# A change to a kernel

A Trainium2 kernel in raw Bass for eight cores. Each change is traced through the code before it is run; then its result is given, and at the end why.

## The inputs

From the reference program:

~~~python
D_MODEL = 1024
BATCH = 4
SEQ = 4096
DEPTH = 1
N_META = 16
CONV_WIDTH = D_MODEL
CONV_KERNEL = 31
POOL_WIDTH = D_MODEL
POOL_WINDOWS = (2, 4, 8, 16)
N_POOL_GROUPS = len(POOL_WINDOWS)
POOL_GROUP_DIM = POOL_WIDTH // N_POOL_GROUPS
N_BRANCHES = 2
D_FF = int(math.ceil(8 * D_MODEL / 3 / 256) * 256)
D_IN = 2 * CONV_WIDTH + POOL_WIDTH + N_BRANCHES * D_MODEL
RMS_EPS = 1e-6
LN_EPS = 1e-5
kernel_name = "hybrid_conv_pool_gated_encoder_block"
def setup_inputs(seed: int = 0) -> dict:
    key = jax.random.key(seed)
    ks = jax.random.split(key, 24)
    f32 = jnp.float32
    L, D = DEPTH, D_MODEL
    def nrm(k, shape, fan_in):
        return jax.random.normal(k, shape, f32) * (fan_in ** -0.5)
    def gain(k, shape):
        return 1.0 + 0.05 * jax.random.normal(k, shape, f32)
    return {
        "x": jax.random.normal(ks[0], (BATCH, SEQ, D), f32),
        "meta_tokens": jax.random.normal(ks[1], (N_META, D), f32),
        "g_mix": gain(ks[2], (L, D)),
        "w_in": nrm(ks[3], (L, D, D_IN), D),
        "b_gate": 0.02 * jax.random.normal(ks[4], (L, N_BRANCHES * D), f32),
        "w_dw": nrm(ks[5], (L, CONV_KERNEL, CONV_WIDTH), CONV_KERNEL),
        "b_dw": 0.02 * jax.random.normal(ks[6], (L, CONV_WIDTH), f32),
        "ln_g": gain(ks[7], (L, CONV_WIDTH)),
        "ln_b": 0.02 * jax.random.normal(ks[8], (L, CONV_WIDTH), f32),
        "w_conv_out": nrm(ks[9], (L, CONV_WIDTH, D), CONV_WIDTH),
        "w_pool": nrm(ks[10], (L, N_POOL_GROUPS, POOL_GROUP_DIM, POOL_GROUP_DIM), POOL_GROUP_DIM),
        "pool_scale": gain(ks[11], (L, POOL_WIDTH)),
        "w_pool_out": nrm(ks[12], (L, POOL_WIDTH, D), POOL_WIDTH),
        "w_o": nrm(ks[13], (L, D, D), D),
        "g_ffn": gain(ks[14], (L, D)),
        "w_ffn_gate": nrm(ks[15], (L, D, D_FF), D),
        "w_ffn_up": nrm(ks[16], (L, D, D_FF), D),
        "w_ffn_down": nrm(ks[17], (L, D_FF, D), D_FF),
        "g_final": gain(ks[18], (D,)),
    }
~~~

## The kernel

This version passes the check below.

~~~python
import collections
import numpy as np
import ml_dtypes
import concourse.bass as bass
import concourse.mybir as mybir
from concourse.bass_utils import run_bass_kernel_spmd
F32 = mybir.dt.float32
BF16 = mybir.dt.bfloat16
ALU = mybir.AluOpType
AF = mybir.ActivationFunctionType
D = 1024
KC = 8
SEQ = 4096
BATCH = 4
NMETA = 16
DFF = 2816
NFC = DFF // 128
NCORES = 8
TOK = 2048
TT = 512
NB = TOK // TT
HALO = 15
NPC = 5
PW = 416
EXT = NPC * PW
HE = EXT // 2
HP = PW // 2
NG = 16
KW = 31
WINS = (2, 4, 8, 16)
RMS_EPS = 1e-6
LN_EPS = 1e-5
NSLOT = 9
PIECES = ((0, 160), (160, 256), (416, 320), (736, 416), (1152, 448), (1600, 480))
NX = len(PIECES)
RW = TOK // 2 + 12
RWP = 1040
THIRDS = ((0, 672), (672, 672), (1344, 704))
S_W = 720
GRAN = 32
QSTRIDE = 1 << 22
PSUM_BASE = 1 << 21
(PC_BGA, PC_BGB, PC_PSC, PC_GMIX, PC_GFFN, PC_GFIN) = range(0, 48, 8)
PC_BDW, PC_LNG, PC_LNB = 48, 64, 80
PC_COLS = 96
class Prod:
    def __init__(self, sem):
        self.sem = sem
        self.count = 0
class Rec(Prod):
    def __init__(self, name, sem, is_pe=False):
        super().__init__(sem)
        self.name = name
        self.is_pe = is_pe
        self.ops = []
        self.waited = {}
class Sched:
    def __init__(self):
        self.bases = {}
        self.lw = {}
        self.rd = {}
        self.gcache = {}
    def gran(self, ap):
        name = ap.tensor.name
        if name not in self.bases:
            return ()
        key = (name, ap.offset, tuple(ap.ap), str(ap.dtype))
        g = self.gcache.get(key)
        if g is not None:
            return g
        base, row = self.bases[name]
        esz = mybir.dt.size(ap.dtype)
        prow, pcnt = [int(v) for v in list(ap.ap)[0]]
        p0 = (int(ap.offset) * esz) // row
        off = (int(ap.offset) * esz) % row
        pstep = max(1, prow * esz // row)
        quads = range(p0 // 32, (p0 + (pcnt - 1) * pstep) // 32 + 1)
        dims = [(int(s), int(c)) for (s, c) in list(ap.ap)[1:]] or [(1, 1)]
        ls, lc = dims[-1]
        span = ((lc - 1) * abs(ls) + 1) * esz
        offs = [off]
        for (s, c) in dims[:-1]:
            if s == 0 or c == 1:
                continue
            offs = [o + i * s * esz for o in offs for i in range(c)]
        gs = set()
        for o in offs:
            lo = (base + o) // GRAN
            hi = (base + o + span - 1) // GRAN + 1
            for q in quads:
                gs.update(range(lo + q * QSTRIDE, hi + q * QSTRIDE))
        g = frozenset(gs)
        self.gcache[key] = g
        return g
    def _deps(self, rg, wg, prod, val):
        deps = {}
        def upd(p, v):
            if deps.get(p, 0) < v:
                deps[p] = v
        lw, rd = self.lw, self.rd
        for g in rg:
            w = lw.get(g)
            if w is not None:
                upd(*w)
        for g in wg:
            w = lw.get(g)
            if w is not None:
                upd(*w)
            r = rd.get(g)
            if r:
                for p, v in r.items():
                    upd(p, v)
        for g in rg:
            r = rd.get(g)
            if r is None:
                rd[g] = {prod: val}
            else:
                r[prod] = val
        for g in wg:
            lw[g] = (prod, val)
            rd[g] = None
        return deps
    def _waits(self, rec, deps):
        for p, v in deps.items():
            if p is rec:
                if rec.is_pe:
                    continue
                assert v <= rec.count, "self-dependency on unsignaled op"
            if rec.waited.get(p, 0) >= v:
                continue
            rec.waited[p] = v
            rec.ops.append(("wait", p.sem, v))
    def _sets(self, reads, writes, xr, xw):
        rg = set(xr)
        for a in reads:
            rg.update(self.gran(a))
        wg = set(xw)
        for a in writes:
            wg.update(self.gran(a))
        return rg, wg
    def op(self, rec, fn, reads, writes, signal=True):
        rg, wg = self._sets(reads, writes, (), ())
        deps = self._deps(rg, wg, rec, rec.count + 1)
        self._waits(rec, deps)
        rec.ops.append(("ins", fn, signal))
        if signal:
            rec.count += 1
    def dma(self, rec, dsem, out_ap, in_ap, xr=(), xw=(), val=None):
        rg, wg = self._sets([in_ap], [out_ap], xr, xw)
        if val is None:
            val = dsem.count + 16
        deps = self._deps(rg, wg, dsem, val)
        if deps.get(dsem) == val:
            del deps[dsem]
        self._waits(rec, deps)
        rec.ops.append(("dma", out_ap, in_ap, dsem.sem))
        dsem.count += 16
    def wait_prod(self, rec, prod, val=None):
        val = prod.count if val is None else val
        if val > 0 and rec.waited.get(prod, 0) < val:
            rec.waited[prod] = val
            rec.ops.append(("wait", prod.sem, val))
def replay(e, rec):
    for o in rec.ops:
        if o[0] == "wait":
            e.wait_ge(o[1], o[2])
        elif o[0] == "ins":
            r = o[1](e)
            if o[2]:
                r.then_inc(rec.sem, 1)
        else:
            e.dma_start(out=o[1], in_=o[2]).then_inc(o[3], 16)
def build_nc():
    nc = bass.Bass("TRN2", target_bir_lowering=False)
    S = Sched()
    def din(name, shape, dt=F32):
        return nc.dram_tensor(name, list(shape), dt, kind="ExternalInput")
    xp_d = din("xp", [128, KC * EXT])
    xr_d = din("xr", [NB, 128, KC * TT])
    w_in = din("w_in", [40, 128, 1024])
    w_co = din("w_conv_out", [8, 128, 1024])
    w_pl = din("w_pool", [4, 128, 512])
    w_po = din("w_pool_out", [8, 128, 1024])
    w_o = din("w_o", [8, 128, 1024])
    w_fg = din("w_ffn_gate", [NFC, 128, 1024])
    w_fu = din("w_ffn_up", [NFC, 128, 1024])
    w_fd = din("w_ffn_down", [8, 128, NFC * 128])
    pc_d = din("pc", [128, PC_COLS])
    ic_d = din("invc", [128, 32])
    em_d = din("emask", [128, 32], BF16)
    wd_d = din("wdw", [128, NG * 32])
    pm_d = din("pmask", [128, 128])
    out_d = nc.dram_tensor("out", [NB, 128, KC * TT], F32, kind="ExternalOutput")
    h1_d = nc.dram_tensor("h1d", [NB, 128, KC * TT], F32, kind="Internal")
    a_d = nc.dram_tensor("ad", [KC, 128, 2, HE], BF16, kind="Internal")
    base0 = (nc.sbuf_base + 63) // 64 * 64
    top = nc.sbuf_top
    cur = [base0]
    uid = [0]
    def at(name, shape, dt, off):
        uid[0] += 1
        t = nc.alloc_sbuf_tensor_at(f"{name}", list(shape), dt, offset=off)
        row = int(np.prod(shape[1:])) * mybir.dt.size(dt)
        assert off + row <= top, (name, off + row, top)
        S.bases[t.name] = (off, row)
        return t
    def reserve(nbytes):
        off = cur[0]
        cur[0] += (nbytes + 63) // 64 * 64
        assert cur[0] <= top, (cur[0], top)
        return off
    def alloc(name, shape, dt):
        return at(name, shape, dt, reserve(int(np.prod(shape[1:])) * mybir.dt.size(dt)))
    pc = alloc("pc_s", [128, PC_COLS], F32)
    ones = alloc("ones_s", [128, 128], F32)
    invc = alloc("invc_s", [128, 32], F32)
    emask = alloc("emask_s", [128, 32], BF16)
    eps = alloc("eps_s", [128, 2], F32)
    tmp8 = alloc("tmp8", [128, 8], F32)
    oA = reserve(KC * EXT * 2)
    oB = reserve(KC * EXT * 4)
    oM = reserve(KC * TOK * 2)
    oW = reserve(16384)
    oS = reserve(NSLOT * 2048)
    NZT = 21
    oZ = reserve(NZT * 2048)
    uT = at("uT", [128, KC, 2, HE], BF16, oA)
    psb = [at(f"psb{c}", [128, EXT], F32, oB + c * EXT * 4) for c in range(KC)]
    sqx = at("sqx", [128, KC, EXT], F32, oB)
    mT = at("mT", [128, KC, 2, TOK // 2], BF16, oM)
    slot = [at(f"wslot{i}", [128, 1024], BF16, oS + i * 2048) for i in range(NSLOT)]
    slotf = [at(f"wslotf{i}", [128, 512], F32, oS + i * 2048) for i in range(NSLOT)]
    def dof(g, h):
        return oB + (g // 2) * EXT * 4 + (2 * (g % 2) + h) * 2048
    d_sb = [[at(f"d{g}_{h}", [128, TT], F32, dof(g, h)) for h in range(2)] for g in range(NG)]
    actX = [[at(f"ax{g}_{h}", [128, TT], BF16, dof(g, h)) for h in range(2)] for g in range(NG)]
    actT = [[at(f"act{c}_{b}", [128, TT], BF16, dof(2 * c + b % 2, b // 2) + 1024) for b in range(NB)]
            for c in range(KC)]
    mrg = [[at(f"mrg{c}_{b}", [128, TT], BF16, dof(2 * c + b % 2, b // 2)) for b in range(NB)]
           for c in range(KC)]
    acc_s = at("acc_s", [128, TOK // 2], F32, oW)
    acc_q = at("acc_q", [128, TOK // 2], F32, oW + 4096)
    wdw = at("wdw_s", [128, NG, 32], F32, oW + 8192)
    pmask = at("pmask_s", [128, 128], F32, oW + 10240)
    weff = at("weff", [128, KC, 1024], BF16, oW)
    xoffs = [oM, oM + 160 * 32, oM + 416 * 32, oZ, oZ + 416 * 32, oW]
    xb = [at(f"xb{i}", [128, KC, n], F32, o) for i, ((_, n), o) in enumerate(zip(PIECES, xoffs))]
    z = oZ
    rep = [at(f"rep{i}", [128, 4, RWP], BF16, z + i * 4 * RWP * 2) for i in range(2)]
    z += 2 * 4 * RWP * 2
    cw = [at(f"cw{i}", [128, 4, 4, 32], BF16, z + i * 1024) for i in range(4)]
    z += 4096
    dsq = [at(f"dsq{i}", [128, TT], F32, z + i * 2048) for i in range(2)]
    z += 4096
    sg = [at(f"sg{i}", [128, PW], F32, z + i * PW * 4) for i in range(2)]
    z += 2 * PW * 4
    aT = [at(f"aT{i}", [128, 2, HE], BF16, z + i * EXT * 2) for i in range(2)]
    z += 2 * EXT * 2
    s1 = at("s1", [128, S_W], F32, z)
    s2 = at("s2", [128, S_W], F32, z + S_W * 4)
    z += 2 * S_W * 4
    assert z <= oZ + NZT * 2048, (z - oZ, NZT * 2048)
    zt = [at(f"zt{i}", [128, TT], F32, oZ + i * 2048) for i in range(NZT)]
    h1b = [at("h1b0", [128, KC, TT], F32, oM), at("h1b1", [128, KC, TT], F32, oM + 16384),
           at("h1b2", [128, KC, TT], F32, oZ + 16384), at("h1b3", [128, KC, TT], F32, oW)]
    sq1 = [at(f"sq1_{i}", [128, TT], F32, oZ + i * 2048) for i in range(3)]
    ac1 = [at(f"ac1_{i}", [128, TT], F32, oZ + 6144 + i * 2048) for i in range(2)]
    sgf = [at(f"sgf{i}", [128, TT], F32, oZ + 10240 + i * 2048) for i in range(3)]
    vT = at("vT", [128, KC, TOK], BF16, oA)
    foff = [oM + i * 4096 for i in range(8)] + [oW + i * 4096 for i in range(4)] + \
           [oB + i * 4096 for i in range(10)]
    fT = [at(f"fT{j}", [128, TOK], BF16, foff[j]) for j in range(NFC)]
    FDB = NFC * 128 * 2
    fdoff = [oB + 40960 + i * FDB for i in range(4)] + [oZ + 16384 + i * FDB for i in range(4)]
    assert fdoff[3] + FDB <= oM and fdoff[7] + FDB <= oZ + NZT * 2048 + 2048
    wfd = [at(f"wfd{c}", [128, NFC, 128], BF16, fdoff[c]) for c in range(KC)]
    h2b = [at("h2b0", [128, KC, TT], F32, oA), at("h2b1", [128, KC, TT], F32, oA + 16384),
           at("h2b2", [128, KC, TT], F32, oS)]
    psum = []
    for i in range(8):
        t = nc.alloc_psum_tensor(f"ps{i}", [128, 512], F32)
        S.bases[t.name] = (PSUM_BASE * GRAN + i * 2048, 2048)
        psum.append(t)
    ring = [0]
    def nb():
        b = ring[0]
        ring[0] = (b + 1) % 6
        return psum[b]
    def sem(name):
        return nc.alloc_semaphore(name)
    PE = Rec("pe", sem("s_pe"), is_pe=True)
    ACT = Rec("act", sem("s_act"))
    DVE = Rec("dve", sem("s_dve"))
    POOL = Rec("pool", sem("s_pool"))
    SP = Rec("sp", sem("s_sp"))
    def dsem(name):
        return Prod(sem(name))
    cst = dsem("d_const")
    pcs = dsem("d_pc")
    wds = dsem("d_wdw")
    pms = dsem("d_pmask")
    slot_sem = [dsem(f"d_slot{i}") for i in range(NSLOT)]
    x_sem = [dsem(f"d_x{i}") for i in range(NX)]
    rep_sem = [dsem(f"d_rep{i}") for i in range(2)]
    ad_sem = [dsem(f"d_ad{i}") for i in range(4)]
    rg_sem = [dsem(f"d_rg{i}") for i in range(2 * KC)]
    h1_sem = [dsem(f"d_h1{i}") for i in range(NB)]
    sp_sem = [dsem(f"d_sp{i}") for i in range(NB)]
    fd_sem = [dsem(f"d_fd{i}") for i in range(KC)]
    h2_sem = [dsem(f"d_h2{i}") for i in range(3)]
    out_sem = dsem("d_out")
    def mm(out, lhsT, rhs, start, stop, signal=None):
        S.op(PE, lambda e: e.matmul(out, lhsT=lhsT, rhs=rhs, start=start, stop=stop),
             [lhsT, rhs], [out], signal=stop if signal is None else signal)
    def act(out, in_, func, bias=None, scale=1.0):
        kw = {}
        reads = [in_]
        if bias is not None:
            kw["bias"] = bias
            reads.append(bias)
        if not isinstance(scale, float):
            reads.append(scale)
        S.op(ACT, lambda e: e.activation(out=out, in_=in_, func=func, scale=scale, **kw), reads, [out])
    def tt(eng, out, a, b, op):
        S.op(eng, lambda e: e.tensor_tensor(out=out, in0=a, in1=b, op=op), [a, b], [out])
    def ts(eng, out, a, s, op):
        S.op(eng, lambda e: e.tensor_scalar(out=out, in0=a, scalar1=s, scalar2=None, op0=op),
             [a] + ([] if isinstance(s, float) else [s]), [out])
    def stt(eng, out, a, s, b, op0, op1):
        S.op(eng, lambda e: e.scalar_tensor_tensor(out=out, in0=a, scalar=s, in1=b, op0=op0, op1=op1),
             [a, b] + ([] if isinstance(s, float) else [s]), [out])
    def pcc(col, c):
        return pc[:, col + c:col + c + 1]
    wl = []
    for c in range(KC):
        wl.append((f"pool{c}", w_in.ap()[16 + c], False))
    for c in range(KC):
        wl.append((f"val{c}", w_in.ap()[c], False))
        wl.append((f"gate{c}", w_in.ap()[8 + c], False))
    def wl_gate(n, c):
        wl.append((f"g{n}{c}", w_in.ap()[(24 if n == "A" else 32) + c], False))
    def wl_po(n):
        wl.append((f"po{n}", w_po.ap()[n], False))
    wl_gate("A", 0)
    wl_gate("A", 1)
    wl_gate("B", 0)
    for g in range(4):
        wl.append((f"wpl{g}", w_pl.ap()[g], True))
    wl_po(0)
    wl_po(1)
    wl_gate("B", 1)
    for n in range(2, KC):
        wl_po(n)
    for c in range(2, KC):
        wl_gate("A", c)
        wl.append((f"co{c - 2}", w_co.ap()[c - 2], False))
        wl_gate("B", c)
    wl.append(("co6", w_co.ap()[6], False))
    wl.append(("co7", w_co.ap()[7], False))
    for c in range(KC):
        wl.append((f"wo{c}", w_o.ap()[c], False))
    for j in range(NFC):
        wl.append((f"fg{j}", w_fg.ap()[j], False))
        wl.append((f"fu{j}", w_fu.ap()[j], False))
    free = collections.deque(range(NSLOT))
    wnext = [0]
    whome = {}
    def load_one():
        name, src, raw = wl[wnext[0]]
        wnext[0] += 1
        s = free.popleft()
        whome[name] = s
        dst = slotf[s][:] if raw else slot[s][:]
        S.dma(POOL, slot_sem[s], dst, src)
    def prefetch():
        while free and wnext[0] < len(wl):
            load_one()
    def w(name, k=None, n0=None, n1=None):
        s = whome[name]
        if k is None:
            return slot[s][:, n0:n1]
        return slot[s][:, k * 128:(k + 1) * 128]
    def release(*names):
        for n in names:
            free.append(whome.pop(n))
        prefetch()
    bg = collections.deque()
    def pump(n):
        for _ in range(n):
            if bg:
                bg.popleft()()
    def pump_until(done, key):
        while key not in done:
            bg.popleft()()
    def x_load(p):
        o, n = PIECES[p]
        S.dma(SP if p == 0 else POOL, x_sem[p], xb[p][:].rearrange("p k t -> p (k t)"), xp_d.ap()[:, KC * o:KC * (o + n)])
    x_load(0)
    S.dma(SP, pcs, pc[:], pc_d.ap())
    for (o, i_) in ((invc[:], ic_d.ap()), (emask[:], em_d.ap())):
        S.dma(SP, cst, o, i_, val=32)
    for p in range(NX):
        if p:
            x_load(p)
        if p < 4:
            load_one()
            load_one()
    prefetch()
    S.op(DVE, lambda e: e.memset(ones[:], 1.0 / D), [], [ones[:]])
    S.op(DVE, lambda e: e.memset(eps[:, 0:1], RMS_EPS), [], [eps[:, 0:1]])
    S.op(DVE, lambda e: e.memset(eps[:, 1:2], LN_EPS), [], [eps[:, 1:2]])
    e_rms, e_ln = eps[:, 0:1], eps[:, 1:2]
    act(tmp8[:, 0:1], e_rms, AF.Ln, bias=e_rms)
    def par(ap):
        return ap.rearrange("p (e x) -> p e x", e=2)
    def alt(ap):
        return ap.rearrange("p (x e) -> p e x", e=2)
    def s1_squares(p):
        o, n = PIECES[p]
        x = xb[p]
        sq = sqx[:, :, o:o + n]
        if p < 3:
            act(sq[:, 0:4, :], x[:, 0:4, :], AF.Square)
            tt(DVE, sq[:, 4:8, :], x[:, 4:8, :], x[:, 4:8, :], ALU.mult)
            tt(DVE, sq[:, 0:4, :], sq[:, 0:4, :], sq[:, 4:8, :], ALU.add)
            tt(DVE, sq[:, 0:2, :], sq[:, 0:2, :], sq[:, 2:4, :], ALU.add)
            tt(DVE, sq[:, 0, :], sq[:, 0, :], sq[:, 1, :], ALU.add)
            return
        eng = DVE if p == 3 else POOL
        for h in range(4):
            act(sq[:, 2 * h:2 * h + 2, :], x[:, 2 * h:2 * h + 2, :], AF.Square)
        tt(eng, sq[:, 0:2, :], sq[:, 0:2, :], sq[:, 2:4, :], ALU.add)
        tt(eng, sq[:, 4:6, :], sq[:, 4:6, :], sq[:, 6:8, :], ALU.add)
        tt(eng, sq[:, 0:2, :], sq[:, 0:2, :], sq[:, 4:6, :], ALU.add)
        tt(eng, sq[:, 0, :], sq[:, 0, :], sq[:, 1, :], ALU.add)
    def s1_norm(p):
        o, n = PIECES[p]
        st = psum[6][:, 0:n]
        mm(st, ones[:], sqx[:, 0, o:o + n], True, True)
        act(st, st, AF.Ln, bias=e_rms)
        act(psum[7][:, 0:n], st, AF.Exp, scale=-0.5)
        for k in range(KC):
            stt(DVE, uT[:, k, :, o // 2:(o + n) // 2], par(xb[p][:, k, :]), pcc(PC_GMIX, k), par(psum[7][:, 0:n]),
                ALU.mult, ALU.mult)
    def pool_tile(p, c):
        o, n = PIECES[p]
        b = nb()
        for k in range(KC):
            mm(par(b[:, 0:n]), w(f"pool{c}", k), uT[:, k, :, o // 2:(o + n) // 2], k == 0, k == KC - 1)
        act(alt(psb[c][:, o:o + n]), par(b[:, 0:n]), AF.Copy)
        if p == NX - 1:
            release(f"pool{c}")
    def tiles(ps, cs):
        for c in cs:
            for p in ps:
                pool_tile(p, c)
    s1_squares(0)
    s1_norm(0)
    s1_squares(1)
    tiles((0,), (0, 1))
    s1_norm(1)
    tiles((1,), (0, 1))
    s1_squares(2)
    tiles((0, 1), (2, 3))
    s1_norm(2)
    tiles((0, 1), (4, 5))
    s1_squares(3)
    tiles((2,), range(6))
    s1_squares(4)
    s1_norm(3)
    tiles((0, 1, 2), (6, 7))
    tiles((3,), range(2))
    s1_squares(5)
    s1_norm(4)
    tiles((3,), range(2, KC))
    tiles((4,), range(1))
    s1_norm(5)
    tiles((4,), range(1, KC))
    tiles((5,), range(KC))
    S.dma(SP, wds, wdw[:].rearrange("p g n -> p (g n)"), wd_d.ap())
    S.dma(SP, pms, pmask[:], pm_d.ap())
    win_done = set()
    def windows(c):
        g = c // 2
        wd = WINS[g]
        out = []
        for ti, (t0, n) in enumerate(THIRDS):
            lo = t0 + HALO - wd // 2
            width = n + wd - 1
            step, tgl = 1, 0
            src = psb[c][:, lo:lo + width]
            while step < wd:
                nw = width - step
                dst = (s1, s2)[tgl][:, 0:nw]
                out.append(lambda dst=dst, a=src[:, 0:nw], b=src[:, step:step + nw]:
                           tt(DVE, dst, a, b, ALU.add))
                src, width = dst, nw
                step *= 2
                tgl ^= 1
            assert width == n
            def fin(src=src, t0=t0, n=n, ti=ti):
                stt(DVE, mT[:, c, :, t0 // 2:(t0 + n) // 2], alt(src), 1.0 / wd,
                    alt(psb[c][:, HALO + t0:HALO + t0 + n]), ALU.mult, ALU.subtract)
                if ti == 2:
                    tt(DVE, tmp8[:], src[:, n - 8:n], invc[:, g * 8:(g + 1) * 8], ALU.mult)
                    tt(DVE, mT[:, c, :, TOK // 2 - 4:TOK // 2], alt(tmp8[:]),
                       alt(psb[c][:, HALO + TOK - 8:HALO + TOK]), ALU.subtract)
                    win_done.add(c)
            out.append(fin)
        return out
    for c in range(KC):
        bg.extend(windows(c))
    def build_cw(g):
        o = cw[g % 4][:].rearrange("p j q (m e) -> p (j q) m e", e=2)
        i0 = emask[:].rearrange("p (m e) -> p m e", e=2).unsqueeze(1).to_broadcast([128, 16, 16, 2])
        ws = wdw[:, g, :]
        i1 = ws.rearrange("p (n e) -> p n e", e=2).unsqueeze(2).to_broadcast([128, 16, 16, 2])
        S.op(POOL, lambda e: e.tensor_tensor(out=o, in0=i0, in1=i1, op=ALU.mult), [emask[:], ws], [cw[g % 4][:]])
    def vg(c):
        for p in range(NPC):
            sl = slice(p * HP, (p + 1) * HP)
            bv, bg_ = nb(), nb()
            for k in range(KC):
                mm(par(bg_[:, 0:PW]), w(f"gate{c}", k), uT[:, k, :, sl], k == 0, k == KC - 1)
            for k in range(KC):
                mm(par(bv[:, 0:PW]), w(f"val{c}", k), uT[:, k, :, sl], k == 0, k == KC - 1)
            s_ = sg[p % 2][:]
            act(s_, bg_[:, 0:PW], AF.Sigmoid)
            tt(DVE, aT[c % 2][:, :, sl], par(bv[:, 0:PW]), par(s_), ALU.mult)
            if p == 2:
                a_out(c, 0, 3 * HP)
            pump(2)
        a_out(c, 3 * HP, HE)
        release(f"gate{c}", f"val{c}")
    def a_out(c, lo, hi):
        h = 0 if lo == 0 else 1
        S.dma(SP, ad_sem[2 * (c % 2) + h], a_d.ap()[c][:, :, lo:hi], aT[c % 2][:, :, lo:hi], xw=[("ad", c, h)])
    def im2col(c):
        for h in range(2):
            S.wait_prod(SP, ad_sem[2 * (c % 2) + h], 16 * (c // 2 + 1))
        for i in range(2):
            tot = rep_sem[i].count + 16 * 8
            for j in range(4):
                for r in range(2):
                    src = bass.AP(a_d, (128 * c + 64 * i + 16 * j) * EXT + HE * r, [[EXT, 16], [1, 4], [1, RW]])
                    S.dma(SP, rep_sem[i], rep[i][r::2, j, 0:RW], src, val=tot)
    def conv(c):
        pump_until(win_done, c)
        for g in (2 * c, 2 * c + 1):
            for h in range(2):
                ps = nb()
                for q in range(4):
                    for j in range(4):
                        o = ps[32 * j:32 * j + 32, :]
                        lt = cw[g % 4][:, j, q, :]
                        x0 = h * TT + 4 * q
                        r_ = rep[g % 2][:, j, x0:x0 + TT]
                        S.op(PE, lambda e, o=o, lt=lt, r_=r_, q=q, j=j: e.matmul(
                            o, lhsT=lt, rhs=r_, start=(q == 0), stop=(q == 3), tile_position=(0, 32 * j)),
                            [lt, r_], [o], signal=(q == 3 and j == 3))
                bd = pc[:, PC_BDW + g:PC_BDW + g + 1]
                act(d_sb[g][h][:], ps[:], AF.Identity, bias=bd)
                tok = slice(h * TT, (h + 1) * TT)
                dq = acc_q[:, tok] if g == 0 else dsq[h][:]
                act(dq, ps[:], AF.Square, bias=bd)
                if g == 1:
                    tt(DVE, acc_s[:, tok], d_sb[0][h][:], d_sb[1][h][:], ALU.add)
                elif g > 1:
                    tt(DVE, acc_s[:, tok], acc_s[:, tok], d_sb[g][h][:], ALU.add)
                if g > 0:
                    tt(POOL, acc_q[:, tok], acc_q[:, tok], dq, ALU.add)
                pump(1)
            if g + 4 < NG:
                build_cw(g + 4)
    for g in range(4):
        build_cw(g)
    vg(0)
    im2col(0)
    vg(1)
    for c in range(2, KC):
        vg(c)
        conv(c - 2)
        im2col(c - 1)
    zfree = collections.deque(range(NZT))
    def ztile():
        return zfree.popleft()
    def tile_mm(wname, rhs, weff_c=None):
        b = nb()
        for k in range(KC):
            lhsT = w(wname, k) if weff_c is None else weff[:, k, weff_c * 128:(weff_c + 1) * 128]
            mm(b[:], lhsT, rhs(k), k == 0, k == KC - 1)
        return b
    def u_rhs(b):
        x0 = (HALO + b % 2) // 2 + (b // 2) * TT
        return lambda k: uT[:, k, 1 - b % 2, x0:x0 + TT]
    sA = {}
    t2 = {}
    def A(c, b):
        ps = tile_mm(f"gA{c}", u_rhs(b))
        i = sA[c, b] = ztile()
        act(zt[i][:], ps[:], AF.Sigmoid, bias=pcc(PC_BGA, c))
    def Bm(c, b):
        ps = tile_mm(f"gB{c}", u_rhs(b))
        i = t2[c, b] = ztile()
        act(zt[i][:], ps[:], AF.Sigmoid, bias=pcc(PC_BGB, c))
    def P(c, b):
        ps = tile_mm(None, lambda k: mT[:, k, b % 2, (b // 2) * TT:(b // 2 + 1) * TT], weff_c=c)
        i = t2[c, b]
        tt(DVE, zt[i][:], ps[:], zt[i][:], ALU.mult)
    ln_done = set()
    def C(c, b):
        ps = tile_mm(f"co{c}", lambda k: actT[k][b][:])
        i, j = sA.pop((c, b)), t2.pop((c, b))
        tt(DVE, zt[i][:], ps[:], zt[i][:], ALU.mult)
        tt(DVE, mrg[c][b][:], zt[i][:], zt[j][:], ALU.add)
        zfree.append(i)
        zfree.append(j)
    zfree = collections.deque(list(range(13, NZT)) + list(range(13)))
    for b in range(NB):
        A(0, b)
        pump(2)
    release("gA0")
    conv(6)
    im2col(7)
    for b in range(NB):
        A(1, b)
        pump(2)
    release("gA1")
    conv(7)
    pump(len(bg))
    lnm = {}
    def ln_stat(h):
        tok = slice(h * TT, (h + 1) * TT)
        pm, pq = (psum[6], psum[7]) if h else (nb(), nb())
        mm(pm[:], pmask[:], acc_s[:, tok], True, True)
        mm(pq[:], pmask[:], acc_q[:, tok], True, True)
        ids = (ztile(),) if h else (ztile(), ztile())
        mean = zt[ids[0]][:]
        var = acc_q[:, tok] if h else zt[ids[1]][:]
        rstd = psum[7][:] if h else var
        act(var, pm[:], AF.Square)
        act(mean, pm[:], AF.Copy)
        tt(DVE, var, pq[:], var, ALU.subtract)
        lnm[h] = (var, mean, rstd, ids)
    def ln_rstd(h):
        var, _, rstd, _ = lnm[h]
        act(var, var, AF.Ln, bias=e_ln)
        act(rstd, var, AF.Exp, scale=-0.5)
    def ln_steps(h):
        _, mean, rstd, ids = lnm[h]
        out = []
        for g in range(NG):
            def step(g=g):
                d = d_sb[g][h][:]
                if h == 0:
                    tt(DVE, d, d, mean, ALU.subtract)
                    d1, m1 = d_sb[g][1][:], lnm[1][1]
                    tt(POOL, d1, d1, m1, ALU.subtract)
                tt(DVE, d, d, rstd, ALU.mult)
                ln_done.add((g, h))
            out.append(step)
        last = out.pop()
        out.append(lambda: (last(), zfree.extend(ids)))
        return out
    def silu(h, c0, c1):
        for c in range(c0, c1):
            rs = rg_sem[h * KC + c]
            for g in (2 * c, 2 * c + 1):
                pump_until(ln_done, (g, h))
                act(actX[g][h][:], d_sb[g][h][:], AF.Silu, bias=pc[:, PC_LNB + g:PC_LNB + g + 1],
                    scale=pc[:, PC_LNG + g:PC_LNG + g + 1])
            for g in (2 * c, 2 * c + 1):
                r0 = 64 * (g % 2)
                for e in range(2):
                    S.dma(SP, rs, actT[c][2 * h + e][r0:r0 + 64, :], actX[g][h][e::2, :], val=64)
    def wps(g, km):
        return slot[whome[f"wpl{g}"]][:, km * 512:km * 512 + 256]
    def wps_scale(g):
        for km in range(2):
            src = slotf[whome[f"wpl{g}"]][:, km * 256:(km + 1) * 256]
            ts(POOL, wps(g, km), src, pcc(PC_PSC, 2 * g + km), ALU.mult)
    def fold(g):
        for ki in range(2):
            for h in range(2):
                ps = nb()
                for km in range(2):
                    mm(ps[:], wps(g, km)[:, ki * 128:(ki + 1) * 128],
                       w(f"po{2 * g + km}", None, h * 512, (h + 1) * 512), km == 0, km == 1)
                act(weff[:, 2 * g + ki, h * 512:(h + 1) * 512], ps[:], AF.Copy)
        release(f"wpl{g}", f"po{2 * g}", f"po{2 * g + 1}")
    for g in range(4):
        wps_scale(g)
    Bm(0, 0)
    Bm(0, 1)
    for h in range(2):
        ln_stat(h)
    Bm(0, 2)
    for h in range(2):
        ln_rstd(h)
        bg.extend(ln_steps(h))
    Bm(0, 3)
    release("gB0")
    def B1(b):
        while not zfree:
            pump(1)
        Bm(1, b)
        pump(2)
    fold(0)
    pump(2)
    B1(0)
    B1(1)
    fold(1)
    pump(2)
    B1(2)
    fold(2)
    pump(2)
    B1(3)
    release("gB1")
    fold(3)
    for b in range(NB):
        P(0, b)
        pump(1)
    silu(0, 0, 4)
    for b in range(NB):
        P(1, b)
        pump(1)
    silu(0, 4, 8)
    for b in range(3):
        A(2, b)
        pump(2)
    for c in range(2, KC):
        for b in range(NB):
            if c > 2:
                A(c, b)
            while not zfree:
                pump(1)
            Bm(c, b)
            P(c, b)
            if c == 2 and b < 2:
                silu(1, 4 * b, 4 * b + 4)
            C(c - 2, b)
            if c == 2 and b == 0:
                A(2, 3)
            pump(2)
        release(f"gA{c}", f"co{c - 2}", f"gB{c}")
    for b in range(NB):
        C(6, b)
    release("co6")
    def x_res(eng, b):
        S.dma(eng, h1_sem[b], h1b[b][:].rearrange("p k t -> p (k t)"), xr_d.ap()[b])
    x_res(POOL, 0)
    for b in range(NB):
        C(7, b)
    release("co7")
    S.wait_prod(SP, slot_sem[whome["wo7"]])
    for b in (1, 2, 3):
        x_res(SP, b)
    def sumsq(src, n, c, eng, w_=TT):
        a = ac1[n % 2][:, 0:w_]
        if c == 0:
            act(a, src, AF.Square)
        else:
            q = sq1[c % 3][:, 0:w_]
            act(q, src, AF.Square)
            tt(eng, a, a, q, ALU.add)
    def rms_stat(n, w_=TT, last=None):
        mm(psum[6][:, 0:w_], ones[:], ac1[n % 2][:, 0:w_], True, last is None)
        if last is not None:
            mm(psum[6][:, 0:w_], ones[:], last, False, True)
        t = sq1[0][:, 0:w_]
        act(t, psum[6][:, 0:w_], AF.Ln, bias=e_rms)
        act(psum[7][:, 0:w_], t, AF.Exp, scale=-0.5)
    def v_norm(b, c):
        h = h1b[b]
        stt(DVE, vT[:, c, b * TT:(b + 1) * TT], h[:, c, :], pcc(PC_GFFN, c), psum[7][:], ALU.mult, ALU.mult)
        if c < KC - 1:
            return
        S.dma(SP, sp_sem[b], h1_d.ap()[b], h[:].rearrange("p k t -> p (k t)"))
    for b in range(NB):
        for c in range(KC):
            ps = nb()
            for k in range(KC):
                mm(ps[:], w(f"wo{c}", k), mrg[k][b][:], k == 0, k == KC - 1)
            h = h1b[b][:, c, :]
            tt(DVE, h, ps[:], h, ALU.add)
            sumsq(h, b, c, POOL)
            if b == NB - 1:
                release(f"wo{c}")
            if b > 1:
                v_norm(b - 2, c)
            if c == KC - 1 and b > 0:
                rms_stat(b - 1)
    def gu(j, b):
        tok = slice(b * TT, (b + 1) * TT)
        pg, pu = nb(), nb()
        for k in range(KC):
            mm(pg[:], w(f"fg{j}", k), vT[:, k, tok], k == 0, k == KC - 1)
        for k in range(KC):
            mm(pu[:], w(f"fu{j}", k), vT[:, k, tok], k == 0, k == KC - 1)
        s_ = sgf[(j * NB + b) % 3][:]
        act(s_, pg[:], AF.Silu)
        tt(DVE, fT[j][:, tok], pu[:], s_, ALU.mult)
    for c in range(KC):
        v_norm(2, c)
    for j in range(2):
        for b in range(2):
            gu(j, b)
    rms_stat(3)
    for c in range(KC):
        v_norm(3, c)
    gu(0, 2)
    gu(1, 2)
    gu(0, 3)
    release("fg0", "fu0")
    gu(1, 3)
    release("fg1", "fu1")
    for j in range(2, NFC):
        for b in range(NB):
            gu(j, b)
        release(f"fg{j}", f"fu{j}")
        if j < 2 + KC:
            c = j - 2
            S.dma(POOL, fd_sem[c], wfd[c][:].rearrange("p j m -> p (j m)"), w_fd.ap()[c])
    def h2_load(b):
        q = b % 3
        S.wait_prod(SP, sp_sem[b])
        S.dma(SP, h2_sem[q], h2b[q][:].rearrange("p k t -> p (k t)"), h1_d.ap()[b])
    for b in range(3):
        h2_load(b)
    def out_norm(b, o, w_):
        h = h2b[b % 3]
        for c in range(KC):
            x = h[:, c, o:o + w_]
            stt(DVE, x, x, pcc(PC_GFIN, c), psum[7][:, 0:w_], ALU.mult, ALU.mult)
            if w_ < TT and c % 2:
                S.dma(SP, out_sem, out_d.ap()[b].rearrange("p (k t) -> p k t", k=KC)[:, c - 1:c + 1, o:o + w_],
                      h[:, c - 1:c + 1, o:o + w_])
        if w_ == TT:
            S.dma(SP, out_sem, out_d.ap()[b], h[:].rearrange("p k t -> p (k t)"))
    parts = [(0, 0, TT), (1, 0, TT), (2, 0, TT), (3, 0, 256), (3, 256, 256)]
    for n, (b, o, w_) in enumerate(parts):
        for c in range(KC):
            ps = nb()
            for j in range(NFC):
                mm(ps[:, 0:w_], wfd[c][:, j, :], fT[j][:, b * TT + o:b * TT + o + w_], j == 0, j == NFC - 1)
            x = h2b[b % 3][:, c, o:o + w_]
            tt(DVE, x, ps[:, 0:w_], x, ALU.add)
            if n == 4 and c == KC - 1:
                act(sq1[c % 3][:, 0:w_], x, AF.Square)
            else:
                sumsq(x, n, c, DVE, w_)
            if c == 1 and n > 0:
                pb, po, pw_ = parts[n - 1]
                rms_stat(n - 1, pw_)
                out_norm(pb, po, pw_)
                if n == 1:
                    h2_load(3)
    rms_stat(4, 256, sq1[(KC - 1) % 3][:, 0:256])
    out_norm(3, 256, 256)
    S.wait_prod(SP, out_sem)
    assert wnext[0] == len(wl) and not bg
    with nc.Block() as block:
        @block.tensor
        def _(e):
            replay(e, PE)
        @block.scalar
        def _(e):
            replay(e, ACT)
        @block.vector
        def _(e):
            replay(e, DVE)
        @block.gpsimd
        def _(e):
            replay(e, POOL)
        @block.sync
        def _(e):
            replay(e, SP)
    return nc
def _cols(wm, n):
    k = wm.shape[0] // 128
    return np.ascontiguousarray(wm.reshape(k, 128, n, 128).transpose(2, 1, 0, 3)).reshape(n, 128, k * 128)
def _host_inputs(inputs):
    f32 = np.float32
    x = np.asarray(inputs["x"], f32)
    meta = np.asarray(inputs["meta_tokens"], f32)
    def arr(name):
        return np.asarray(inputs[name], f32)[0]
    def fm(v):
        return np.asarray(v, f32).reshape(KC, 128).T
    pc = np.zeros((128, PC_COLS), f32)
    bg = arr("b_gate")
    for col, v in ((PC_BGA, bg[:D]), (PC_BGB, bg[D:]), (PC_PSC, arr("pool_scale")), (PC_GMIX, arr("g_mix")),
                   (PC_GFFN, arr("g_ffn")), (PC_GFIN, np.asarray(inputs["g_final"], f32))):
        pc[:, col:col + 8] = fm(v)
    for col, v in ((PC_BDW, arr("b_dw")), (PC_LNG, arr("ln_g")), (PC_LNB, arr("ln_b"))):
        pc[:, col:col + NG] = np.repeat(v.reshape(NG, 64), 2, 1).T
    zero = np.zeros((1, D), f32)
    wdw = arr("w_dw")
    taps = np.stack([np.concatenate([wdw, zero], 0), np.concatenate([zero, wdw], 0)], 0)
    wdw_t = taps.reshape(2, 4, 8, NG, 4, 16).transpose(5, 2, 3, 4, 1, 0).reshape(128, NG * 32)
    emask = np.zeros((128, 32), ml_dtypes.bfloat16)
    emask[np.arange(128)[:, None], 2 * (np.arange(128) // 8)[:, None] + np.arange(2)[None, :]] = 1
    pmask = np.zeros((128, 128), f32)
    pmask[0::2, 0::2] = 1.0 / D
    pmask[1::2, 1::2] = 1.0 / D
    T = SEQ + NMETA
    w_pool = arr("w_pool")
    shared = {
        "w_in": _cols(arr("w_in"), 40),
        "w_conv_out": _cols(arr("w_conv_out"), 8),
        "w_pool": np.ascontiguousarray(
            w_pool.transpose(0, 2, 1).reshape(4, 2, 128, 256).transpose(0, 2, 1, 3)).reshape(4, 128, 512),
        "w_pool_out": np.ascontiguousarray(arr("w_pool_out")).reshape(8, 128, 1024),
        "w_o": _cols(arr("w_o"), 8),
        "w_ffn_gate": _cols(arr("w_ffn_gate"), NFC),
        "w_ffn_up": _cols(arr("w_ffn_up"), NFC),
        "w_ffn_down": _cols(arr("w_ffn_down"), 8),
        "pc": pc, "emask": emask, "pmask": pmask, "wdw": np.ascontiguousarray(wdw_t),
    }
    maps = []
    for core in range(NCORES):
        b, half = core // 2, core % 2
        xe = np.zeros((EXT, D), f32)
        if half == 0:
            xe[0:HALO] = meta[NMETA - HALO:NMETA]
            xe[HALO:] = x[b, 0:EXT - HALO]
        else:
            xe[0:HALO + TOK] = x[b, TOK - HALO:SEQ]
        invc = np.zeros((128, 32), f32)
        for g, w in enumerate(WINS):
            left = w // 2
            right = w - 1 - left
            for jj in range(8):
                if half == 0:
                    cnt = w
                else:
                    t = T - 8 + jj
                    cnt = min(t + right + 1, T) - max(t - left, 0)
                invc[:, g * 8 + jj] = 1.0 / cnt
        m = dict(shared)
        m["xp"] = np.concatenate(
            [xe[o:o + n].reshape(n // 2, 2, KC, 128).transpose(3, 2, 1, 0).reshape(128, KC * n) for o, n in PIECES], 1)
        m["xr"] = np.ascontiguousarray(
            xe[HALO:HALO + TOK].reshape(2, TT, 2, KC, 128).transpose(0, 2, 4, 3, 1)).reshape(NB, 128, KC * TT)
        m["invc"] = invc
        maps.append(m)
    return maps
def _gather(results, core):
    o = np.asarray(results[core]["out"]).reshape(2, 2, 128, KC, TT)
    return o.transpose(0, 4, 1, 3, 2).reshape(TOK, D)
_NC_CACHE = {}
def kernel(**inputs):
    maps = _host_inputs(inputs)
    if "nc" not in _NC_CACHE:
        _NC_CACHE["nc"] = build_nc()
    nc = _NC_CACHE["nc"]
    res = run_bass_kernel_spmd(nc, maps, core_ids=list(range(NCORES)))
    out = np.empty((BATCH, SEQ, D), np.float32)
    for core in range(NCORES):
        b, half = core // 2, core % 2
        out[b, half * TOK:(half + 1) * TOK] = _gather(res.results, core)
    return out
~~~

## The check

Each version is built for the chip and then run in the instruction-level simulator with its race detector on. The run must end, and the outputs must be finite and agree with the reference within bounds. A version can fail by a data race, a semaphore race, a deadlock, NaN or inf, wrong values, a read of memory that it has not written, or a refusal by the build. The simulator fills memory that was never written with NaN and refuses most reads of bytes that still belong to an earlier tile.

## Change 1, to the kernel above

~~~diff
--- before.py
+++ after.py
@@ -1,6 +1,5 @@
 import collections
 import numpy as np
-import ml_dtypes
 import concourse.bass as bass
 import concourse.mybir as mybir
 from concourse.bass_utils import run_bass_kernel_spmd
@@ -35,8 +34,8 @@
 NX = len(PIECES)
 RW = TOK // 2 + 12
 RWP = 1040
-THIRDS = ((0, 672), (672, 672), (1344, 704))
-S_W = 720
+HALVES = ((0, 1024), (1024, 1024))
+S_W = 1040
 GRAN = 32
 QSTRIDE = 1 << 22
 PSUM_BASE = 1 << 21
@@ -187,8 +186,7 @@
     w_fd = din("w_ffn_down", [8, 128, NFC * 128])
     pc_d = din("pc", [128, PC_COLS])
     ic_d = din("invc", [128, 32])
-    em_d = din("emask", [128, 32], BF16)
-    wd_d = din("wdw", [128, NG * 32])
+    cw_d = din("cw", [NG, 128, 512])
     pm_d = din("pmask", [128, 128])
     out_d = nc.dram_tensor("out", [NB, 128, KC * TT], F32, kind="ExternalOutput")
     h1_d = nc.dram_tensor("h1d", [NB, 128, KC * TT], F32, kind="Internal")
@@ -214,7 +212,6 @@
     pc = alloc("pc_s", [128, PC_COLS], F32)
     ones = alloc("ones_s", [128, 128], F32)
     invc = alloc("invc_s", [128, 32], F32)
-    emask = alloc("emask_s", [128, 32], BF16)
     eps = alloc("eps_s", [128, 2], F32)
     tmp8 = alloc("tmp8", [128, 8], F32)
     oA = reserve(KC * EXT * 2)
@@ -232,6 +229,7 @@
     slotf = [at(f"wslotf{i}", [128, 512], F32, oS + i * 2048) for i in range(NSLOT)]
     def dof(g, h):
         return oB + (g // 2) * EXT * 4 + (2 * (g % 2) + h) * 2048
+    d2_sb = [at(f"dd{g}", [128, 2 * TT], F32, dof(g, 0)) for g in range(NG)]
     d_sb = [[at(f"d{g}_{h}", [128, TT], F32, dof(g, h)) for h in range(2)] for g in range(NG)]
     actX = [[at(f"ax{g}_{h}", [128, TT], BF16, dof(g, h)) for h in range(2)] for g in range(NG)]
     actT = [[at(f"act{c}_{b}", [128, TT], BF16, dof(2 * c + b % 2, b // 2) + 1024) for b in range(NB)]
@@ -240,17 +238,15 @@
            for c in range(KC)]
     acc_s = at("acc_s", [128, TOK // 2], F32, oW)
     acc_q = at("acc_q", [128, TOK // 2], F32, oW + 4096)
-    wdw = at("wdw_s", [128, NG, 32], F32, oW + 8192)
-    pmask = at("pmask_s", [128, 128], F32, oW + 10240)
+    pmask = at("pmask_s", [128, 128], F32, oW + 8192)
+    cw = [at(f"cw{i}", [128, 4, 4, 32], BF16, oW + 8704 + i * 1024) for i in range(3)]
     weff = at("weff", [128, KC, 1024], BF16, oW)
     xoffs = [oM, oM + 160 * 32, oM + 416 * 32, oZ, oZ + 416 * 32, oW]
     xb = [at(f"xb{i}", [128, KC, n], F32, o) for i, ((_, n), o) in enumerate(zip(PIECES, xoffs))]
     z = oZ
     rep = [at(f"rep{i}", [128, 4, RWP], BF16, z + i * 4 * RWP * 2) for i in range(2)]
     z += 2 * 4 * RWP * 2
-    cw = [at(f"cw{i}", [128, 4, 4, 32], BF16, z + i * 1024) for i in range(4)]
-    z += 4096
-    dsq = [at(f"dsq{i}", [128, TT], F32, z + i * 2048) for i in range(2)]
+    dsq = [at("dsq0", [128, 2 * TT], F32, z), at("dsq1", [128, 2 * TT], F32, oW + 11776)]
     z += 4096
     sg = [at(f"sg{i}", [128, PW], F32, z + i * PW * 4) for i in range(2)]
     z += 2 * PW * 4
@@ -297,7 +293,7 @@
         return Prod(sem(name))
     cst = dsem("d_const")
     pcs = dsem("d_pc")
-    wds = dsem("d_wdw")
+    cw_sem = [dsem(f"d_cw{i}") for i in range(3)]
     pms = dsem("d_pmask")
     slot_sem = [dsem(f"d_slot{i}") for i in range(NSLOT)]
     x_sem = [dsem(f"d_x{i}") for i in range(NX)]
@@ -326,6 +322,8 @@
     def ts(eng, out, a, s, op):
         S.op(eng, lambda e: e.tensor_scalar(out=out, in0=a, scalar1=s, scalar2=None, op0=op),
              [a] + ([] if isinstance(s, float) else [s]), [out])
+    def ts2(eng, out, a, s, s2_, op0, op1):
+        S.op(eng, lambda e: e.tensor_scalar(out=out, in0=a, scalar1=s, scalar2=s2_, op0=op0, op1=op1), [a, s], [out])
     def stt(eng, out, a, s, b, op0, op1):
         S.op(eng, lambda e: e.scalar_tensor_tensor(out=out, in0=a, scalar=s, in1=b, op0=op0, op1=op1),
              [a, b] + ([] if isinstance(s, float) else [s]), [out])
@@ -397,8 +395,7 @@
         S.dma(SP if p == 0 else POOL, x_sem[p], xb[p][:].rearrange("p k t -> p (k t)"), xp_d.ap()[:, KC * o:KC * (o + n)])
     x_load(0)
     S.dma(SP, pcs, pc[:], pc_d.ap())
-    for (o, i_) in ((invc[:], ic_d.ap()), (emask[:], em_d.ap())):
-        S.dma(SP, cst, o, i_, val=32)
+    S.dma(SP, cst, invc[:], ic_d.ap())
     for p in range(NX):
         if p:
             x_load(p)
@@ -454,6 +451,40 @@
         for c in cs:
             for p in ps:
                 pool_tile(p, c)
+    win_done = set()
+    def windows(c, ti):
+        g = c // 2
+        wd = WINS[g]
+        out = []
+        t0, n = HALVES[ti]
+        lo = t0 + HALO - wd // 2
+        width = n + wd - 1
+        step, tgl = 1, 0
+        src = psb[c][:, lo:lo + width]
+        m = mT[:, c, :, t0 // 2:(t0 + n) // 2]
+        own = alt(psb[c][:, HALO + t0:HALO + t0 + n])
+        if wd == 2:
+            out.append(lambda: (tt(DVE, m, alt(src[:, 0:n]), own, ALU.subtract),
+                                win_done.add(c) if ti else None))
+            return out
+        while step < wd:
+            nw = width - step
+            dst = (s1, s2)[tgl][:, 0:nw]
+            out.append(lambda dst=dst, a=src[:, 0:nw], b=src[:, step:step + nw]:
+                       tt(DVE, dst, a, b, ALU.add))
+            src, width = dst, nw
+            step *= 2
+            tgl ^= 1
+        assert width == n
+        def fin(src=src):
+            stt(DVE, m, alt(src), 1.0 / wd, own, ALU.mult, ALU.subtract)
+            if ti:
+                tt(DVE, tmp8[:], src[:, n - 8:n], invc[:, g * 8:(g + 1) * 8], ALU.mult)
+                tt(DVE, mT[:, c, :, TOK // 2 - 4:TOK // 2], alt(tmp8[:]),
+                   alt(psb[c][:, HALO + TOK - 8:HALO + TOK]), ALU.subtract)
+                win_done.add(c)
+        out.append(fin)
+        return out
     s1_squares(0)
     s1_norm(0)
     s1_squares(1)
@@ -475,47 +506,19 @@
     tiles((3,), range(2, KC))
     tiles((4,), range(1))
     s1_norm(5)
-    tiles((4,), range(1, KC))
-    tiles((5,), range(KC))
-    S.dma(SP, wds, wdw[:].rearrange("p g n -> p (g n)"), wd_d.ap())
+    for c in range(KC):
+        bg.extend(windows(c, 0))
+    for c in range(1, KC):
+        pool_tile(4, c)
+        pump(1)
+    for c in range(KC):
+        pool_tile(5, c)
+        pump(1)
     S.dma(SP, pms, pmask[:], pm_d.ap())
-    win_done = set()
-    def windows(c):
-        g = c // 2
-        wd = WINS[g]
-        out = []
-        for ti, (t0, n) in enumerate(THIRDS):
-            lo = t0 + HALO - wd // 2
-            width = n + wd - 1
-            step, tgl = 1, 0
-            src = psb[c][:, lo:lo + width]
-            while step < wd:
-                nw = width - step
-                dst = (s1, s2)[tgl][:, 0:nw]
-                out.append(lambda dst=dst, a=src[:, 0:nw], b=src[:, step:step + nw]:
-                           tt(DVE, dst, a, b, ALU.add))
-                src, width = dst, nw
-                step *= 2
-                tgl ^= 1
-            assert width == n
-            def fin(src=src, t0=t0, n=n, ti=ti):
-                stt(DVE, mT[:, c, :, t0 // 2:(t0 + n) // 2], alt(src), 1.0 / wd,
-                    alt(psb[c][:, HALO + t0:HALO + t0 + n]), ALU.mult, ALU.subtract)
-                if ti == 2:
-                    tt(DVE, tmp8[:], src[:, n - 8:n], invc[:, g * 8:(g + 1) * 8], ALU.mult)
-                    tt(DVE, mT[:, c, :, TOK // 2 - 4:TOK // 2], alt(tmp8[:]),
-                       alt(psb[c][:, HALO + TOK - 8:HALO + TOK]), ALU.subtract)
-                    win_done.add(c)
-            out.append(fin)
-        return out
     for c in range(KC):
-        bg.extend(windows(c))
-    def build_cw(g):
-        o = cw[g % 4][:].rearrange("p j q (m e) -> p (j q) m e", e=2)
-        i0 = emask[:].rearrange("p (m e) -> p m e", e=2).unsqueeze(1).to_broadcast([128, 16, 16, 2])
-        ws = wdw[:, g, :]
-        i1 = ws.rearrange("p (n e) -> p n e", e=2).unsqueeze(2).to_broadcast([128, 16, 16, 2])
-        S.op(POOL, lambda e: e.tensor_tensor(out=o, in0=i0, in1=i1, op=ALU.mult), [emask[:], ws], [cw[g % 4][:]])
+        bg.extend(windows(c, 1))
+    def load_cw(g):
+        S.dma(POOL, cw_sem[g % 3], cw[g % 3][:].rearrange("p j q m -> p (j q m)"), cw_d.ap()[g])
     def vg(c):
         for p in range(NPC):
             sl = slice(p * HP, (p + 1) * HP)
@@ -552,7 +555,7 @@
                 for q in range(4):
                     for j in range(4):
                         o = ps[32 * j:32 * j + 32, :]
-                        lt = cw[g % 4][:, j, q, :]
+                        lt = cw[g % 3][:, j, q, :]
                         x0 = h * TT + 4 * q
                         r_ = rep[g % 2][:, j, x0:x0 + TT]
                         S.op(PE, lambda e, o=o, lt=lt, r_=r_, q=q, j=j: e.matmul(
@@ -561,21 +564,21 @@
                 bd = pc[:, PC_BDW + g:PC_BDW + g + 1]
                 act(d_sb[g][h][:], ps[:], AF.Identity, bias=bd)
                 tok = slice(h * TT, (h + 1) * TT)
-                dq = acc_q[:, tok] if g == 0 else dsq[h][:]
+                dq = acc_q[:, tok] if g == 0 else dsq[g % 2][:, tok]
                 act(dq, ps[:], AF.Square, bias=bd)
-                if g == 1:
-                    tt(DVE, acc_s[:, tok], d_sb[0][h][:], d_sb[1][h][:], ALU.add)
-                elif g > 1:
-                    tt(DVE, acc_s[:, tok], acc_s[:, tok], d_sb[g][h][:], ALU.add)
-                if g > 0:
-                    tt(POOL, acc_q[:, tok], acc_q[:, tok], dq, ALU.add)
-                pump(1)
-            if g + 4 < NG:
-                build_cw(g + 4)
-    for g in range(4):
-        build_cw(g)
+            if g == 1:
+                tt(DVE, acc_s[:], d2_sb[0][:], d2_sb[1][:], ALU.add)
+            elif g > 1:
+                tt(DVE, acc_s[:], acc_s[:], d2_sb[g][:], ALU.add)
+            if g > 0:
+                tt(DVE, acc_q[:], acc_q[:], dsq[g % 2][:], ALU.add)
+            pump(2)
+            if g + 3 < NG:
+                load_cw(g + 3)
     vg(0)
     im2col(0)
+    for g in range(3):
+        load_cw(g)
     vg(1)
     for c in range(2, KC):
         vg(c)
@@ -652,10 +655,7 @@
         for g in range(NG):
             def step(g=g):
                 d = d_sb[g][h][:]
-                if h == 0:
-                    tt(DVE, d, d, mean, ALU.subtract)
-                    d1, m1 = d_sb[g][1][:], lnm[1][1]
-                    tt(POOL, d1, d1, m1, ALU.subtract)
+                tt(DVE, d, d, mean, ALU.subtract)
                 tt(DVE, d, d, rstd, ALU.mult)
                 ln_done.add((g, h))
             out.append(step)
@@ -678,7 +678,10 @@
     def wps_scale(g):
         for km in range(2):
             src = slotf[whome[f"wpl{g}"]][:, km * 256:(km + 1) * 256]
-            ts(POOL, wps(g, km), src, pcc(PC_PSC, 2 * g + km), ALU.mult)
+            if WINS[g] == 2:
+                ts2(POOL, wps(g, km), src, pcc(PC_PSC, 2 * g + km), 0.5, ALU.mult, ALU.mult)
+            else:
+                ts(POOL, wps(g, km), src, pcc(PC_PSC, 2 * g + km), ALU.mult)
     def fold(g):
         for ki in range(2):
             for h in range(2):
@@ -897,9 +900,10 @@
     zero = np.zeros((1, D), f32)
     wdw = arr("w_dw")
     taps = np.stack([np.concatenate([wdw, zero], 0), np.concatenate([zero, wdw], 0)], 0)
-    wdw_t = taps.reshape(2, 4, 8, NG, 4, 16).transpose(5, 2, 3, 4, 1, 0).reshape(128, NG * 32)
-    emask = np.zeros((128, 32), ml_dtypes.bfloat16)
-    emask[np.arange(128)[:, None], 2 * (np.arange(128) // 8)[:, None] + np.arange(2)[None, :]] = 1
+    vals = taps.reshape(2, 4, 8, NG, 4, 16).transpose(3, 5, 2, 4, 1, 0)
+    cw = np.zeros((NG, 16, 8, 4, 4, 16, 2), f32)
+    for i in range(16):
+        cw[:, i, :, :, :, i, :] = vals[:, i]
     pmask = np.zeros((128, 128), f32)
     pmask[0::2, 0::2] = 1.0 / D
     pmask[1::2, 1::2] = 1.0 / D
@@ -915,7 +919,7 @@
         "w_ffn_gate": _cols(arr("w_ffn_gate"), NFC),
         "w_ffn_up": _cols(arr("w_ffn_up"), NFC),
         "w_ffn_down": _cols(arr("w_ffn_down"), 8),
-        "pc": pc, "emask": emask, "pmask": pmask, "wdw": np.ascontiguousarray(wdw_t),
+        "pc": pc, "pmask": pmask, "cw": cw.reshape(NG, 128, 512),
     }
     maps = []
     for core in range(NCORES):
~~~

### Trace

1. Hunks in order.
- `THIRDS` becomes `HALVES`; `S_W` 720 to 1040 (`s1`, `s2`).
- DRAM `emask` and `wdw` replaced by fp32 `cw`; SBUF `emask` dropped.
- New alias `d2_sb[g]` [128, 1024] fp32 at `dof(g, 0)`.
- `pmask` to oW+8192, three `cw` at oW+8704, `dsq0` at z, `dsq1` at oW+11776.
- `cw_sem` replaces `wds`; `ts2` added; `cst` carries one DMA.
- `windows(c, ti)` rewritten with a `wd == 2` path; first halves are pumped among `pool_tile(4/5, c)`.
- `load_cw` replaces `build_cw`.
- `conv`: ring of 3, DVE accumulation 1024 wide, `pump(2)`.
- `ln_steps`: both subtractions on DVE.
- `wps_scale`: factor 0.5 for group 0.
- Host builds `cw`.

2. Space in oZ. `rep` 16640, `dsq0` 4096, `sg` 3328, `aT` 8320, `s1` and `s2` 8320: 40704 of 43008. `s1` spans 32384..36544, `s2` 36544..40704. The widest intermediate is 1024+15−1 = 1038, inside 1040. In oW: `pmask` 8192..8704, `cw` 8704..11776, `dsq1` 11776..15872, below 16384 and disjoint.

3. Do early windows clobber live x pieces? `xb[3]` spans oZ 0..13312 and `xb[4]` 13312..27648, so `s1` and `s2` lie above both. `mT[:, c]` holds 4096 bytes per c and aliases `xb[0..2]` (oM 0..23552). Those were last read by ACT squares and by DVE in `s1_norm(2)`, all recorded earlier, so `_deps` emits the waits from `rd`.

4. Is the source of a first half written? The highest column read is `lo + width` = 15−8+1039 = 1046, and `own` ends at 1039. Pieces 0..3 cover columns 0..1151, and `tiles((3,), range(2, KC))` precedes the first pump. The `sqx` scratch for pieces 4 and 5 touches columns from 1152 upward only. Second halves read up to 1031+1039 = 2070 of 2080 and are queued after `pool_tile(5, 7)`.

5. Queue count. Items per half: c=0,1 one each; c=2,3 three; c=4,5 four; c=6,7 five; 26 in total, 52 for both halves. The tile loops pump 15; `vg(0)`, `vg(1)`, `vg(2)` pump 10 each, reaching 45 before `conv(0)`. `win_done` gains c only at `ti` 1, items 27 and 28 for c=0,1. `conv(0)` pumps 4 and `vg(3)` the last 3. `conv(c)` overwrites `psb[c]` only after `pump_until(win_done, c)`. Each chain of `s1`/`s2` steps is contiguous in the deque, and nothing else writes those bytes until the `zt` tiles 15..19, handed out from `A(0, b)` when the queue is empty.

6. Arithmetic for `wd == 2`. `lo` = t0+14, so `alt(src[:, 0:n])` is p[t−1] and `own` is p[t]. The old value (p[t−1]+p[t])/2 − p[t] equals 0.5·(p[t−1]−p[t]). The missing 0.5 enters through `ts2` on `wps(0, km)`, which `fold(0)` turns into `weff[:, 0:2]`, the rows that multiply `mT[:, 0:2]`. The factor lands on the right chunks. Is the dropped `invc` correction needed? With left=1, right=0, cnt = min(t+1, T) − (t−1) = 2 for t up to T−1, so it changed nothing. The lambdas capture `src`, `m`, `own` per call of `windows`, and `src` is not rebound before the early `return out`.

7. `ts2` on POOL. Operands are SBUF only, with a pointer scalar `pcc` and an immediate 0.5; `[a, s]` are both in the read set. The output `wps(0, km)` covers bytes km·1024..+512 and the source km·1024..+1024, starting at the same address, with the bf16 write trailing the fp32 read per partition. km=0 writes 0..512 and leaves the km=1 source intact. The builder's handling of a pointer paired with an immediate on this engine is not printed.

8. Host `cw`. The old product gave `cw[p, (j q), m, e]` = emask[p, m, e]·wdw[p, g, (j q), e], with p = i·8+r and the mask set where m = p//8. The old transpose ordered (16, 8, NG, j, q, e); the new `vals` orders (NG, 16, 8, j, q, e), and `cw[:, i, :, :, :, i, :] = vals[:, i]` places the value at m = i. Both sides have shape (NG, 8, 4, 4, 2). The reshape gives 128 partitions and 4·4·16·2 = 512 columns, matching `p (j q m)`.

9. `load_cw`. The DMA casts fp32 to bf16; the Trainium skill, "DMA: Bandwidth & Descriptors", allows a cast only from GpSimd, and the call uses `POOL`. First loads g=0,1,2 go to slots 0,1,2 with value 16. They alias `xb[5]` (oW 0..15360), whose readers are the ACT squares and the DVE `s1_norm(5)`; `S.dma` waits on both. In `conv`, g=0 reads slot 0, then `load_cw(3)` rewrites it. The PE reads carry value `rec.count + 1`, reached by the signalled `q == 3 and j == 3` matmul; "PSUM — Partial Sum Buffer" states that matmuls complete in program order. The write also waits on `cw_sem[0] >= 16`, so one DMA is in flight per semaphore. Middle: g=7 reads slot 1, loaded after g=4, at value 48. Last: g=12 loads 15 into slot 0 at 96; g=13..15 load nothing.

10. Can the new POOL waits deadlock? Every wait names a count recorded earlier and signalled, or signalled before the dependent is recorded. Record order is therefore a valid schedule. `cst` reaches 16 and the `invc` read waits for 16.

11. Accumulation. `dof(g, 1)` = `dof(g, 0)`+2048, so `d2_sb[g]` covers exactly `d_sb[g][0]` and `d_sb[g][1]`; it is registered in `S.bases` by `at`, so byte granules match and DVE waits on ACT. g=0: ACT writes both halves of `acc_q`. g=1: `acc_s` = d0+d1, `acc_q` += `dsq[1]`, both halves written in the h loop. g=2 uses `dsq[0]`; g=3 rewrites `dsq[1]` after waiting for the DVE read of g=1. Consecutive DVE updates of `acc_s` get a self wait, since only PE skips it.

12. Does a read under the name `dd{g}` count as reading another tile's bytes? ACT wrote them under `d{g}_{h}`. These are raw `alloc_sbuf_tensor_at` aliases; the passing run already reads `slotf`-loaded and `slot`-written bytes of one region, but `wps` is written under `slot` and read under `slot`, the source under `slotf`. `psb` is written and read as `psb`, `actX` as `actX`, `actT` as `actT`, `mrg` as `mrg`. Every printed alias of the passing code writes under the name it later reads; the pair `slot`/`slotf` appears to exist for that purpose. No instruction ever writes `d2_sb`. At g=1, `tt(DVE, acc_s[:], d2_sb[0][:], d2_sb[1][:], ALU.add)` reads bytes last written as `d0_0`, `d0_1`, `d1_0`, `d1_1`. The simulator refuses most reads of bytes that still belong to an earlier tile, and this read meets that description on every schedule.

13. Remaining places. In `ln_steps`, h=0 and h=1 each subtract their own `mean` once; `ids` are released after each half's last step, so the h=1 mean stays live. `weff` overwrites `pmask`, `cw` and `dsq1` in `fold`, after `conv(7)` and `ln_stat`, with tracked waits. Removing the POOL adds removes only waits for accesses that no longer exist.

14. Weighing. Space, ordering, counts and arithmetic close in steps 2 to 11. The one possible build objection, `ts2`, rests on no printed line. The certain finding is step 12: the first read of `d2_sb` in `conv(0)`, under a name that never wrote those bytes. The forecast is a refused read of memory held by another tile.

Verdict before the run: it reads memory that it has not written, or goes out of bounds (chance of passing: 17 in 100).

### Result

The version read memory that it had not written, or went out of bounds.

~~~text
RuntimeError: Attempt to read data for sbuf tensor dd0_77 (id: 40) accessed memory that's potentially conflicting with
  - d0_0_93 (line 200, 
~~~

## Trying a fix

Step 12 found this fault. The refused read is through `dd0_77`, the tensor of `d2_sb[0]`; `d0_0_93`, the tensor of `d_sb[0][0]`, is the conflicting one, and the message is cut after "line 200,". The repair makes each `d_sb` entry a slice of `d2_sb`.

~~~diff
--- before.py
+++ after.py
@@ -231,5 +231,5 @@
         return oB + (g // 2) * EXT * 4 + (2 * (g % 2) + h) * 2048
     d2_sb = [at(f"dd{g}", [128, 2 * TT], F32, dof(g, 0)) for g in range(NG)]
-    d_sb = [[at(f"d{g}_{h}", [128, TT], F32, dof(g, h)) for h in range(2)] for g in range(NG)]
+    d_sb = [[d2_sb[g][:, h * TT:(h + 1) * TT] for h in range(2)] for g in range(NG)]
     actX = [[at(f"ax{g}_{h}", [128, TT], BF16, dof(g, h)) for h in range(2)] for g in range(NG)]
     actT = [[at(f"act{c}_{b}", [128, TT], BF16, dof(2 * c + b % 2, b // 2) + 1024) for b in range(NB)]
@@ -563,5 +563,5 @@
                             [lt, r_], [o], signal=(q == 3 and j == 3))
                 bd = pc[:, PC_BDW + g:PC_BDW + g + 1]
-                act(d_sb[g][h][:], ps[:], AF.Identity, bias=bd)
+                act(d_sb[g][h], ps[:], AF.Identity, bias=bd)
                 tok = slice(h * TT, (h + 1) * TT)
                 dq = acc_q[:, tok] if g == 0 else dsq[g % 2][:, tok]
@@ -655,5 +655,5 @@
         for g in range(NG):
             def step(g=g):
-                d = d_sb[g][h][:]
+                d = d_sb[g][h]
                 tt(DVE, d, d, mean, ALU.subtract)
                 tt(DVE, d, d, rstd, ALU.mult)
@@ -668,5 +668,5 @@
             for g in (2 * c, 2 * c + 1):
                 pump_until(ln_done, (g, h))
-                act(actX[g][h][:], d_sb[g][h][:], AF.Silu, bias=pc[:, PC_LNB + g:PC_LNB + g + 1],
+                act(actX[g][h][:], d_sb[g][h], AF.Silu, bias=pc[:, PC_LNB + g:PC_LNB + g + 1],
                     scale=pc[:, PC_LNG + g:PC_LNG + g + 1])
             for g in (2 * c, 2 * c + 1):
~~~

ACT writes, the wide DVE reads, `ln_steps` and `silu` now share one tensor per g, with unchanged bytes and waits. The new risk is reading half 1 after `actX[g][0]` has overwritten half 0. The passing kernel already reads the km=1 part of `slotf` after writing km=0 through `slot`, so ownership likely goes by bytes. No space is added. The pointer-and-immediate `ts2` could fail next. Chance of passing: 85 in 100.

The patched version passed the check.

The run confirms that slices of `d2_sb[g]` meet the check with the 1024-wide adds kept; it also accepted `ts2` and the reads of half 1 after `actX[g][0]` is written. The patch changes no address, operation or wait, so it quiets the check while the program does the same. It gives up no overlap and no part of the change. Nothing was run on a chip, and no hunk is proven alone.

## Why change 1 failed

The deciding rule comes from the check and the message: the simulator refuses most reads of bytes that still belong to an earlier tile. Before the change, the sums read each `d_sb[g][h]` under the name that wrote it.

By the code only the checker objects: `at` registers both names in `S.bases`, `gran` maps them to the same byte granules, and DVE waits on ScalarE's writes. The version was not run on a chip.

The trace in hindsight. Step 12 decided it, with the right cause.

Step 4 is off by one: 1046 is the exclusive end of the slice, so the highest column read is 1045, and `own` likewise ends at 1038. Its conclusion stands.

Step 7 left open how the builder handles `ts2` with a pointer and an immediate on GpSimd. The build accepted it in the patched version, which also keeps the arithmetic of steps 6 and 8. The check's pass answers those doubts for the simulator, within its bounds, and not for the chip.

To carry over. When a change adds a second `alloc_sbuf_tensor_at` name over existing bytes, check before each read through either name which name last wrote those bytes; the simulator refuses most reads of bytes that still belong to another name, even where the waits are correct. Slices of one tensor avoid the second name.
